# A change to a kernel

A Trainium2 kernel in Tile for eight cores. Each change is traced through the code before it is run; then its result is given, and at the end why.

## The inputs

From the reference program:

~~~python
D_MODEL = 1024
BATCH = 1
SEQ = 256
DEPTH = 2
D_SSD = D_MODEL
SSD_HEADDIM = 64
SSD_HEADS = D_SSD // SSD_HEADDIM
SSD_GROUPS = 4
HEADS_PER_GROUP = SSD_HEADS // SSD_GROUPS
SSD_STATE = 128
CHUNK = 128
CONV_WIDTH = 3
CONV_XBC = D_SSD + 2 * SSD_GROUPS * SSD_STATE
D_SC = D_MODEL
SC_GROUPS = 16
D_MIX = D_SSD + D_SC
D_FF = ((8 * D_MODEL // 3 + 255) // 256) * 256
RMS_EPS = 1e-5
DT_MIN = 1e-3
DT_MAX = 1e-1
IN_COLS = D_SSD + CONV_XBC + 2 * SSD_HEADS + 3 * D_SC
SPLIT_POINTS = (D_SSD,
                D_SSD + CONV_XBC,
                D_SSD + CONV_XBC + SSD_HEADS,
                D_SSD + CONV_XBC + 2 * SSD_HEADS,
                D_SSD + CONV_XBC + 2 * SSD_HEADS + D_SC,
                D_SSD + CONV_XBC + 2 * SSD_HEADS + 2 * D_SC)
kernel_name = 'bidir_hybrid_ssd_shortconv_convffn'
_first_inputs = setup_float32
_narrow_inputs = setup_float32
~~~

The reference program's inputs, by name, type and shape, before any split over the cores:

~~~text
x: bfloat16 [1, 256, 1024]
w_in: bfloat16 [2, 1024, 6176]
conv_xbc_w: bfloat16 [2, 3, 2048]
conv_xbc_b: bfloat16 [2, 2048]
dt_bias_f: bfloat16 [2, 16]
dt_bias_b: bfloat16 [2, 16]
a_log_f: bfloat16 [2, 16]
a_log_b: bfloat16 [2, 16]
d_skip: bfloat16 [2, 16]
ssd_norm_w: bfloat16 [2, 1024]
sc_conv_w: bfloat16 [2, 3, 1024]
w_out: bfloat16 [2, 2048, 1024]
norm1_w: bfloat16 [2, 1024]
norm2_w: bfloat16 [2, 1024]
w_ffn_up: bfloat16 [2, 1024, 5632]
ffn_conv_w: bfloat16 [2, 3, 5632]
ffn_conv_b: bfloat16 [2, 5632]
w_ffn_down: bfloat16 [2, 2816, 1024]
final_norm_w: bfloat16 [1024]
~~~

## The kernel

This version passes the check below. Parts that the changes do not touch are left out, as marked.

~~~python
import numpy as np
import ml_dtypes
import concourse.bass as bass
import concourse.tile as tile
from concourse import mybir
F32 = mybir.dt.float32
BF = mybir.dt.bfloat16
ACT = mybir.ActivationFunctionType
OP = mybir.AluOpType
ALL8 = ("core_a", "core_b", "hbm")
L = 256
EPS = 1e-5
DFF = 2816
FC = 352
TW = (128, 128, 96)
LNEXP = "natural_log_exp_and_others"
EXPTANH = "exp_and_others"
SILU = "silu_and_others"
def input_shard_spec():
    return {
        "w_out": (None, None, ALL8),
        "w_ffn_down": (None, None, ALL8),
# ... lines 23 to 32 left out
def kernel(tc: tile.TileContext, ins: dict, outs: list) -> None:
# ... lines 34 to 45 left out
    ):
        def bank(name, dt=F32, w=512):
            return ps.tile([128, w], dt, name=name, tag="bank")
        xt = sb.tile([128, 2, 1024], BF, name="xt")
        eye = sb.tile([128, 128], BF, name="eye")
        nc.scalar.dma_start(out=eye[:], in_=eye_d[:])
        n1r = sb.tile([8, 128], BF, name="n1r")
# ... lines 53 to 57 left out
        cst = sb.tile([128, 512], BF, name="cst")
        ident = eye[:]
        upm, lom, aft, bef = [cst[:, 128 * i : 128 * i + 128] for i in range(4)]
        vr = sb.tile([8, 128], BF, name="vr")
        hr = sb.tile([2, 10], BF, name="hr")
        selt = sb.tile([128, 2, 256], BF, name="selt")
        def load_heads(eng, js):
            names = ("dt_bias_f", "dt_bias_b", "a_log_f", "a_log_b", "d_skip")
            for j in js:
                eng.dma_start(out=hr[:, 2 * j : 2 * j + 2], in_=ins[names[j]][:, :])
        load_heads(nc.gpsimd, (0, 1))
        R8 = sb.tile([8, 1216], BF, name="R8")
        ones_b = sb.tile([128, 256], BF, name="ones_b")
        nc.vector.memset(ones_b[:], 1.0)
        nc.vector.memset(R8[:, 384:512], 0.0)
        Rb = sb.tile([128, 384], BF, name="Rb")
        nc.vector.memset(Rb[:], 0.0)
        cw = ins["conv_xbc_w"].rearrange("l t c -> (l t) c")
        cb = ins["conv_xbc_b"]
        gp = nc.gpsimd.partition_id()
        for dst, src in ((R8[0:6], cw), (Rb[0:2], cb)):
            nc.gpsimd.dma_start(
                out=dst[:, 128:384].rearrange("r (j c) -> r j c", j=2),
                in_=src[:, 1024:2048].rearrange("r (j c) -> r j c", j=2)[:, :, bass.ds((gp // 2) * 128, 128)],
            )
        eps = sb.tile([128, 1], F32, name="eps")
        nc.vector.memset(eps[:], EPS)
        rawBC = sb.tile([128, 2, 258], BF, name="rawBC")
        xraw = sb.tile([128, 258], BF, name="xraw")
        ucv = sb.tile([128, 258], BF, name="ucv")
        rawF = [sb.tile([128, 2, 258], BF, name=f"rawF{t}") for t in range(3)]
        for t in (rawBC[:, :, ::257], xraw[:, ::257], ucv[:, ::257], *[r[:, :, ::257] for r in rawF]):
            nc.gpsimd.memset(t, 0.0)
        nc.gpsimd.affine_select(
            selt[:],
            ones_b[:].unsqueeze(1).broadcast_to([128, 2, 256]),
# ... lines 94 to 99 left out
        for i, (sgn, op) in enumerate(((1, OP.is_ge), (-1, OP.is_ge), (-1, OP.is_gt), (1, OP.is_gt))):
            nc.gpsimd.affine_select(
                cst[:, 128 * i : 128 * i + 128],
                ones_b[:, 0:128],
# ... lines 104 to 109 left out
        W = [{}, {}]
        def load(l, names, after=None):
            d = W[l]
            wi = w_in[l].rearrange("(k p) c -> p k c", p=128)
            offs = {
                "B": (sp // 2) * 128 + 2048,
                "C": (sp // 2) * 128 + 2560,
                "xs": sp * 128 + 1024,
                "z": sp * 128,
                "c": sp * 128 + 4128,
                "v": sp * 128 + 5152,
                "b": sp * 128 + 3104,
            }
            todo = []
            for name in names:
                name, _, part = name.partition(".")
                k0, k1 = map(int, part.split("-")) if part else (0, 8)
                ks = slice(k0, k1)
                if name == "dt":
                    t = sb.tile([128, 8, 32], BF, name=f"w_dt{l}")
                    todo.append((t[:], wi[:, :, 3072:3104]))
                elif name in offs:
                    t = d[name] if k0 else sb.tile([128, 8, 128], BF, name=f"w_{name}{l}")
                    todo.append((t[:, ks], wi[:, ks, bass.ds(offs[name], 128)]))
                elif name == "out":
                    t = sb.tile([128, 16, 128], BF, name=f"w_out{l}")
                    wo = ins["w_out"][l].rearrange("(k p) c -> p k c", p=128)
                    todo += [(t[:, 0:8], wo[:, 0:8]), (t[:, 8:16], wo[:, 8:16])]
                elif name in ("upg", "upu"):
                    g = int(name == "upu")
                    if "up" not in d:
                        d["up"] = sb.tile([128, 2, 8, FC], BF, name=f"w_up{l}")
                    t = d["up"]
                    wu = ins["w_ffn_up"][l].rearrange("(k p) c -> p k c", p=128)
                    todo.append((t[:, g, ks], wu[:, ks, bass.ds(sp * FC + g * DFF, FC)]))
                elif name == "dn":
                    t = sb.tile([128, 8, 3, 128], BF, name=f"w_dn{l}")
                    wd = ins["w_ffn_down"][l]
                    todo.append(
                        (
                            t[:, :, 0:2, :].rearrange("p r t c -> p r (t c)"),
                            wd.rearrange("(r f) c -> r (f c)", r=8)[:, 0 : 256 * 128].rearrange(
                                "r (p q) -> p r q", p=128
                            ),
                        )
                    )
                    todo.append((t[0:96, :, 2], wd.rearrange("(r f) c -> f r c", r=8)[256:352]))
                d[name] = t
            for dst, src in todo:
                i = nc.sync.dma_start(out=dst, in_=src)
                if after is not None:
                    tc.add_manual_dep(
                        i.ins,
                        after.ins.name,
                        mybir.DependencyInfo(mybir.DependencyClass.Sync, mybir.DependencyReason.DATA),
                        reason="weight load paced behind the exchanges",
                    )
                    after = None
        load(0, ("B",))
        load(0, ("dt",))
        load_heads(nc.sync, (2, 3, 4))
        load(0, ("C",))
        load(0, ("xs",))
        nc.sync.dma_start(out=R8[0:6, 0:128], in_=cw[:, bass.ds(sp * 128, 128)])
        nc.sync.dma_start(out=Rb[0:2, 0:128], in_=cb[:, bass.ds(sp * 128, 128)])
        load(0, ("z",))
        nc.sync.dma_start(out=vr[0:2, :], in_=ins["ssd_norm_w"][:, :])
        nc.sync.dma_start(out=R8[0:6, 384:512], in_=ins["sc_conv_w"].rearrange("l t c -> (l t) c"))
        load(0, ("c",))
        nc.sync.dma_start(out=vr[2:4, :], in_=ins["norm2_w"][:, :])
        def ffn_taps(r0, src):
            n = src.shape[0]
            nc.sync.dma_start(
                out=R8[r0 : r0 + n, 512:1216].rearrange("r (g c) -> r g c", g=2),
                in_=src.rearrange("r (g c) -> r g c", g=2)[:, :, bass.ds(sp * FC, FC)],
            )
        ffn_taps(0, ins["ffn_conv_w"].rearrange("l t c -> (l t) c"))
        load(0, ("v",))
        ffn_taps(6, ins["ffn_conv_b"])
        load(0, ("b", "out", "upg.0-2"))
        fwb = sb.tile([128, 128], BF, name="fwb")
        nc.gpsimd.dma_start(out=fwb[:], in_=ins["final_norm_w"][:].unsqueeze(0).broadcast_to([128, 128]))
        nc.gpsimd.dma_start(out=vr[4:6, :], in_=ins["norm1_w"][:, bass.ds(gp * 128, 128)])
        gpar = [sb.tile([128, 8, 2], F32, name=f"gpar{l}") for l in range(2)]
        ysc_g = [sb.tile([128, 2, 8, 128], BF, name="yscg")] * 2
        yss_g = [sb.tile([128, 2, 8, 128], BF, name="yssg")] * 2
        h_g = [sb.tile([128, 2, 8, 128], BF, name=f"hg{l}") for l in range(3)]
        hpar = [sb.tile([128, 8, 2], F32, name="hpar1") if l == 1 else sb.tile([8, L], BF, name=f"hpar{l}") for l in range(3)]
        act_g = [
            [sb.tile([TW[t], 8, L] if t < 2 else [TW[t], 2, 8, 128], BF, name=f"actg{t}") for t in range(3)]
        ] * 2
        fin_g = [sb.tile([128, 8, 128], BF, name=f"fin_g{c}") for c in range(2)]
        fin_s = [sb.tile([128, 8, 1], F32, name=f"fin_s{c}") for c in range(2)]
        shared = [*gpar, ysc_g[0], yss_g[0], *h_g, *hpar, *act_g[0], *fin_g, *fin_s]
        with tc.collective(replica_groups=groups, shared_outs=[t[:] for t in shared], sems=40) as cc:
            semi = iter(cc.sems)
            order = tc.manual_schedule()
            order.__enter__()
            dmy = pe.tile([128, 512], F32, name="dmy")
            def warm(n):
                for _ in range(n):
                    nc.tensor.matmul(dmy[:, 0:L], ones_b[:, 0:128], ones_b[:], start=True, stop=True)
            def gather(dst, src, pat="R p f -> S p R f"):
                s = next(semi)
                n = cc.remote_dma_broadcast_einops(dst, src, remote_sem=s, repeat=pat)
                cc.wait_inc(s, n, acquire=[dst])
            mk = sb.tile([1, 16], F32, name="mk")
            mki = iter(range(16))
            def mark():
                i = next(mki)
                return nc.gpsimd.memset(mk[:, i : i + 1], 0.0)
            def gather_row(dst, src):
                gather(dst, src, "R p f -> S (R p) f")
            def send_columns(p, sq, dst):
                for c in range(2):
                    nc.tensor.matmul(
                        p[:, c : c + 1], sq[:, 128 * c : 128 * c + 128], ones_b[:, 0:1], start=True, stop=True
                    )
                col = w2.tile([128, 2], F32, name="col", tag="col")
                i = nc.vector.tensor_copy(col[:], p[:, 0:2])
                gather(dst[:], col[:])
                return i
            def sumsq(name, src, dst_par):
                sq = w2.tile([128, L], BF, name=name + "_sq", tag="sq")
# ... lines 234 to 236 left out
                def send():
                    p = bank(name + "_sp")
                    if dst_par is hpar[1]:
                        return send_columns(p, sq, dst_par)
                    i = nc.tensor.matmul(p[:, 0:L], ones_b[:, 0:128], sq[:], start=True, stop=True)
                    row = w2.tile([1, L], BF, name=name + "_row", tag="row")
                    nc.vector.tensor_copy(row[:], p[0:1, 0:L])
                    gather_row(dst_par[:], row[:])
                    return i
                return send, isq
            def rstd_mm(name, par, lhs):
                p = bank(name + "_p")
                nc.tensor.matmul(p[:, 0:L], lhs, par[:], start=True, stop=True)
                return p
            def rstd_act(name, p, width, n=L):
                ln = w2.tile([128, 258], F32, name=name + "_ln", tag="rln")
                nc.scalar.activation(ln[:, 0:n], p[:, 0:n], ACT.Ln, scale=1.0 / width, bias=eps[:])
                r = w2.tile([128, 258], F32, name=name + "_r", tag="rr")
                nc.scalar.activation(r[:, 0:n], ln[:, 0:n], ACT.Exp, scale=-0.5)
                return r, ln
            vp = nc.vector.partition_id()
            warm(11)
            ss = sb.tile([128, 2], F32, name="ss")
            sqx = wk.tile([128, 1024], BF, name="sqx")
            nT = sb.tile([128, 8, L], BF, name="nT")
            pts = []
            for i in range(4):
# ... lines 264 to 273 left out
                if i == 0:
                    n1p = bank("n1p", BF, 128)
                    nc.tensor.transpose(n1p[:, 0:8], n1r[:], ident[0:8, 0:8])
                    n1w = sb.tile([128, 8], F32, name="n1w")
                    nc.vector.tensor_copy(n1w[:], n1p[:, 0:8])
                    for k in range(4):
                        nc.scalar.activation(
                            nT[:, k, 0:128], pt[:, 128 * k : 128 * k + 128], ACT.Copy, scale=n1w[:, k : k + 1]
                        )
                    nc.scalar.activation(sqx[:], xt[:, 1], ACT.Square, accum_out=ss[:, 1:2])
# ... lines 284 to 291 left out
            def col_rstd(tot):
                lss = w2.tile([128, 2], F32, name="lss", tag="lss")
                nc.scalar.activation(lss[:], tot, ACT.Ln, scale=1.0 / 1024, bias=eps[:])
                rs = w2.tile([128, 2], F32, name="rs", tag="rs")
                nc.scalar.activation(rs[:], lss[:], ACT.Exp, scale=-0.5)
                rsh = w2.tile([128, 2, 2], BF, name="rsh", tag="rsh")
                nc.vector.tensor_copy(rsh[:, 0], rs[:])
                nc.vector.tensor_tensor(rsh[:, 1], rs[:], rsh[:, 0], OP.subtract)
                return rs, rsh
            def rstd_spread(rsh):
                p = bank("rp")
                for c in range(2):
                    for i in range(2):
                        nc.tensor.matmul(
                            p[:, 128 * c : 128 * c + 128],
                            rsh[:, i, c : c + 1].broadcast_to([128, 128]),
                            ident,
                            start=i == 0,
                            stop=i == 1,
                        )
                return p
            rcol, rsh = col_rstd(ss[:])
            cvT = sb.tile([128, 4, 6], F32, name="cvT")
            fT = sb.tile([128, 2, 3, 8], F32, name="fT")
            dg = sb.tile([128, 2, 4, 3, 128], BF, name="dg")
            dI = sb.tile([128, 2, 2, 128], BF, name="dI")
            fdg = sb.tile([128, 2, 3, 3, 128], BF, name="fdg")
            def taps(dst, specs):
                p = bank("tp", BF, 64)
                for i, s in enumerate(specs):
                    n = s.shape[1]
                    nc.tensor.transpose(p[0:n, 8 * i : 8 * i + 6], s, ident[0:6, 0:6])
                nc.vector.tensor_copy(dst, p[:, 0 : 8 * len(specs)].rearrange("p (n f) -> p n f", f=8)[:, :, 0:6])
            def diag(eng, o, cols):
                n, m = cols.shape
                if eng is nc.gpsimd:
                    eng.tensor_tensor(
                        o,
                        ident[0:n, 0:n].unsqueeze(1).broadcast_to([n, m, n]),
# ... lines 331 to 333 left out
                else:
                    for i in range(m):
                        if eng is nc.scalar:
                            eng.activation(o[:, i], ident[0:n, 0:n], ACT.Copy, scale=cols[:, i : i + 1])
                        else:
                            eng.tensor_scalar(o[:, i], ident[0:n, 0:n], cols[:, i : i + 1], None, OP.mult)
            def make_dg(l, js, eng):
                for j in js:
                    diag(eng, dg[:, l, j], cvT[:, j, 3 * l : 3 * l + 3])
            def make_dI(l, eng):
                diag(eng, dI[:, l], dsk[:, l])
            def make_fdg(l, eng, gt):
                for g, t in gt:
                    n = TW[t]
                    diag(eng, fdg[0:n, g, t, :, 0:n], fT[0:n, g, t, 3 * l : 3 * l + 3])
            FG = [(0, 0), (1, 0), (1, 1), (1, 2)]
            pf = sb.tile([128, 6], F32, name="pf")
            h = sb.tile([128, L], F32, name="h0")
            def vec_params():
                p = bank("vp", BF, 16)
                nc.tensor.transpose(p[:, 0:6], vr[0:6], ident[0:6, 0:6])
                nc.vector.tensor_copy(pf[:], p[:, 0:6])
                nc.vector.tensor_scalar(pf[:, 0:2], pf[:, 0:2], 0.5, None, OP.mult)
                taps(cvT[:, 3:4], [R8[0:6, 384:512]])
                make_dg(0, (3,), nc.gpsimd)
            def ffn_params():
                p = bank("tpf", BF, 64)
                for g in range(2):
                    for t in range(3):
                        o = 512 + FC * g
                        s = R8[:, o + t : o + 256 : 2] if t < 2 else R8[:, o + 256 : o + 352]
                        nc.tensor.transpose(p[0 : TW[t], 24 * g + 8 * t : 24 * g + 8 * t + 8], s, ident[0:8, 0:8])
                pv = p[:, 0:48].rearrange("p (g t f) -> p g t f", g=2, t=3)
                nc.vector.tensor_copy(fT[:, :, 0:2], pv[:, :, 0:2])
                nc.vector.tensor_copy(fT[0:96, :, 2], pv[0:96, :, 2])
            def residual_input():
                p = bank("xsT", BF, 256)
                for c in range(2):
                    nc.tensor.transpose(p[:, 128 * c : 128 * c + 128], xs_sl[:, c], ident)
                return p
            for l in range(2):
                w = W[l]
                def nk(k, c=None, nT=nT, l=l):
                    if l == 0:
                        return nT[:, k] if c is None else nT[:, k, 128 * c : 128 * c + 128]
                    return nT[:, :, k] if c is None else nT[:, c, k]
                def proj(p, name, w=w, c=None):
                    for k in range(8):
                        nc.tensor.matmul(p, w[name][:, k], nk(k, c), start=k == 0, stop=k == 7)
                def two(t):
                    return t[:].rearrange("p (n f) -> p n f", n=2)
                pcv = [None, None]
                def bias_bc(j, pcv=pcv):
                    pcv[j] = bank("cBC")
                    nc.tensor.matmul(
                        pcv[j][:, 0:L], Rb[:, 128 + 128 * j : 256 + 128 * j], selt[:, l], start=True, stop=False
                    )
# ... lines 391 to 393 left out
                rstd = w2.tile([128, 258], F32, name="rstd", tag="rr")
                rsq = w2.tile([128, L], F32, name="rsq", tag="rsq")
# ... lines 396 to 400 left out
                def my_dt(c, pdt=pdt):
                    v = pdt[:, 32 * c : 32 * c + 32].rearrange("p (j h) -> p j h", j=2)
                    return v[:, :, bass.ds(vp * 2, 2)]
                def proj_dt(c, w=w):
                    for k in range(8):
                        nc.tensor.matmul(
                            pdt[:, 32 * c : 32 * c + 32], nk(k, c), w["dt"][:, k], start=k == 0, stop=k == 7
                        )
                if l == 0:
# ... lines 410 to 415 left out
                    hb = sb.tile([128, 2, 10], F32, name="hb")
                    nc.vector.tensor_copy(hb[:], hp[:, 0:20].rearrange("p (l c) -> p l c", l=2))
                    xb = wk.tile([128, 2, 4], F32, name="xb")
                    for c in range(2):
                        nc.vector.scalar_tensor_tensor(
# ... lines 421 to 424 left out
                            OP.mult,
                            OP.add,
                        )
                    taps(cvT[:, 1:3], [R8[0:6, 128:256], R8[0:6, 256:384]])
                    make_dg(0, (1, 2), nc.gpsimd)
                    nx = wk.tile([128, 2, 4], F32, name="nx")
                    nc.vector.scalar_tensor_tensor(nx[:], xb[:], -1.0, xb[:], OP.mult, OP.min)
                    nA = sb.tile([128, 2, 4], F32, name="nA")
# ... lines 433 to 435 left out
                else:
                    proj_dt(0)
                    send_sumsq()
                    proj(pB[:, 0:128], "B", c=0)
                    proj_dt(1)
                    proj(pB[:, 128:L], "B", c=1)
                    tot = wk.tile([128, 2], F32, name="tot")
                    nc.vector.tensor_reduce(
                        tot[:], hpar[1][:].rearrange("p r c -> p c r"), axis=mybir.AxisListType.X, op=OP.add
                    )
                    rcol, rsh = col_rstd(tot[:])
# ... lines 447 to 449 left out
                if l == 1:
                    xb = wk.tile([128, 2, 4], F32, name="xb")
                    for c in range(2):
                        nc.vector.scalar_tensor_tensor(
# ... lines 454 to 457 left out
                            OP.mult,
                            OP.add,
                        )
                    nx = wk.tile([128, 2, 4], F32, name="nx")
                    nc.vector.scalar_tensor_tensor(nx[:], xb[:], -1.0, xb[:], OP.mult, OP.min)
                ex = wk.tile([128, 2, 4], F32, name="ex")
                nc.scalar.activation(ex[:], nx[:], ACT.Exp)
                lg = wk.tile([128, 2, 4], F32, name="lg")
# ... lines 466 to 471 left out
                dt = wk.tile([128, 2, 4], F32, name="dt")
                nc.vector.scalar_tensor_tensor(dt[:], xb[:], 0.0, lg[:], OP.max, OP.add)
                av = wk.tile([128, 2, 4], BF, name="av")
                nc.vector.scalar_tensor_tensor(
                    av[:], dt[:], -1.0, nA[:, l].unsqueeze(1).broadcast_to([128, 2, 4]), OP.mult, OP.mult
                )
                aup = wk.tile([128, 2, 2, 2, 128], BF, name="aup")
                def mk_aup(g):
                    (nc.vector if g == 0 else nc.gpsimd).tensor_tensor(
                        aup[:, g],
                        (upm if g == 0 else lom).unsqueeze(1).unsqueeze(1).broadcast_to([128, 2, 2, 128]),
                        av[:, :, 2 * g : 2 * g + 2].rearrange("p c h -> p h c").unsqueeze(3).broadcast_to([128, 2, 2, 128]),
                        OP.mult,
                    )
# ... lines 486 to 488 left out
                dt8 = wk.tile([128, 2, 4], F32, name="dt8")
                nc.gpsimd.tensor_scalar(dt8[:], dt[:], 0.125, None, OP.mult)
                nc.vector.tensor_tensor(rawBC[:, 1, 1:257], pC[:, 0:L], rstd[:, 0:L], OP.mult)
                if l == 0:
                    dsk = sb.tile([128, 2, 2], F32, name="dsk")
                    nc.gpsimd.tensor_scalar(dsk[:], hb[:, :, 8:10], 0.5, None, OP.mult)
                    make_dI(0, nc.gpsimd)
                tBC = wk.tile([128, 2, L], F32, name="tBC")
                BC = wk.tile([128, 2, L], BF, name="BC")
                def conv_bc(j):
# ... lines 499 to 504 left out
                    if j == 1:
                        for g in range(2):
# ... lines 507 to 512 left out
                            )
                    nc.scalar.activation(tBC[:, j], o, ACT.Tanh, scale=0.5)
                if l == 0:
                    conv_bc(0)
                if l == 0:
                    taps(cvT[:, 0:1], [R8[0:6, 0:128]])
                    make_dg(0, (0,), nc.scalar)
                pxs = bank("pxs")
                proj(pxs[:, 0:L], "xs")
# ... lines 522 to 529 left out
                for j in range(2):
                    nc.vector.scalar_tensor_tensor(BC[:, j], tBC[:, j], 1.0, pcv[j][:, 0:L], OP.add, OP.mult)
                E = wk.tile([128, 3, 2, 2, 128], BF, name="E")
                def diag_decay(g):
                    v = bank("vd")
                    nc.tensor.matmul(v[:], aft if g == 0 else bef, aup[:, g], start=True, stop=True)
                    nc.scalar.activation(
                        E[:, g], v[:].rearrange("p (h c f) -> p h c f", h=2, c=2), ACT.Exp
                    )
                def off_decay():
                    v = bank("voff")
                    for g in range(2):
                        nc.tensor.matmul(
                            v[:, 256 * g : 256 * g + 256], ones_b[:, 0:128], aup[:, g, :, 1 - g], start=True, stop=True
                        )
                    return v
                def off_exp(v):
                    nc.scalar.activation(
                        E[:, 2].rearrange("p h c f -> p c h f"),
                        v[:].rearrange("p (c h f) -> p c h f", c=2, h=2),
                        ACT.Exp,
                    )
# ... lines 552 to 559 left out
                tx = wk.tile([128, 256], F32, name="tx")
                nc.scalar.activation(tx[:], pcx[:, 0:L], ACT.Tanh, scale=0.5)
                ea = wk.tile([128, 4], F32, name="ea")
                nc.scalar.activation(ea[:], pcv[1][:, L : L + 4], ACT.Exp)
                wo = wk.tile([128, 2, 2], F32, name="wo")
                for g in range(2):
                    nc.gpsimd.tensor_tensor(
                        wo[:, g], ea[:, 2 * g : 2 * g + 2], dt8[:, g, 2 * g : 2 * g + 2], OP.mult
                    )
                xk = wk.tile([128, 2, 128], BF, name="xk")
                nc.vector.scalar_tensor_tensor(
                    xk[:].rearrange("p c f -> p (c f)"), tx[:], 1.0, pcx[:, 0:L], OP.add, OP.mult
                )
                xd = wk.tile([128, 2, 2, 2, 64], BF, name="xd")
                for d in range(2):
                    nc.gpsimd.tensor_tensor(
                        xd[:, d],
                        xk[:].rearrange("p c (h f) -> p c h f", h=2),
# ... lines 578 to 580 left out
                xo = wk.tile([128, 2, 2, 64], BF, name="xo")
                nc.gpsimd.tensor_tensor(
                    xo[:],
                    xk[:].rearrange("p c (h f) -> p c h f", h=2),
# ... lines 585 to 596 left out
                scs = wk.tile([128, 3, 2, 128], BF, name="scs")
# ... lines 598 to 608 left out
                nc.scalar.copy(scs[:, 2], sc[:, 128:384].rearrange("p (c f) -> p c f", c=2))
                nc.scalar.activation(rsq[:], rstd[:, 0:L], ACT.Square)
                M = wk.tile([128, 3, 2, 2, 128], BF, name="M")
                for c in range(2):
                    nc.vector.tensor_tensor(
                        M[:, 0:2, :, c],
                        E[:, 0:2, :, c],
                        scs[:, 0:2, c].unsqueeze(2).broadcast_to([128, 2, 2, 128]),
                        OP.mult,
                    )
                zr = wk.tile([128, L], F32, name="zr")
                nc.vector.tensor_tensor(zr[:], pz[:, 0:L], rstd[:, 0:L], OP.mult)
                tz = wk.tile([128, L], F32, name="tz")
                nc.scalar.activation(tz[:], zr[:], ACT.Tanh, scale=0.5)
                nc.vector.tensor_tensor(
                    M[:, 2], E[:, 2], scs[:, 2].unsqueeze(1).broadcast_to([128, 2, 2, 128]), OP.mult
                )
                if l == 0:
                    xs_sl = wk.tile([128, 2, 128], BF, name="xs_sl")
                    nc.gpsimd.tensor_copy(xs_sl[:], xt[:, :, bass.ds(gp * 128, 128)])
                    ffn_params()
                    make_fdg(0, nc.gpsimd, FG[1:2])
                else:
                    make_fdg(1, nc.gpsimd, FG[2:])
                sz = wk.tile([128, L], F32, name="sz")
                nc.vector.scalar_tensor_tensor(sz[:], tz[:], 1.0, zr[:], OP.add, OP.mult)
                pc = bank("pc")
                def proj_c(ks, w=w):
                    for k in ks:
                        nc.tensor.matmul(pc[:, 0:L], w["c"][:, k], nk(k), start=k == 0, stop=k == 7)
                proj_c(range(5))
                y = bank("y")
                for hh in range(2):
                    for c in range(2):
                        o = y[64 * hh : 64 * hh + 64, 128 * c : 128 * c + 128]
                        q = 1 - c
                        nc.tensor.matmul(o, xk[:, c, 64 * hh : 64 * hh + 64], dI[:, l, hh], start=True, stop=False)
                        nc.tensor.matmul(o, xd[:, 0, c, hh], M[:, 0, hh, c], start=False, stop=False)
                        nc.tensor.matmul(o, xd[:, 1, c, hh], M[:, 1, hh, c], start=False, stop=False)
                        nc.tensor.matmul(o, xo[:, q, hh], M[:, 2, hh, q], start=False, stop=True)
                y2 = wk.tile([128, L], F32, name="y2")
                nc.vector.tensor_tensor(y2[:], y[:, 0:L], sz[:], OP.mult)
                yw = wk.tile([128, L], BF, name="yw")
                nc.vector.tensor_scalar(yw[:], y2[:], pf[:, l : l + 1], None, OP.mult)
                sq = w2.tile([128, L], BF, name="gsq", tag="sq")
                nc.scalar.activation(sq[:], y2[:], ACT.Square)
                nc.scalar.preload_act_table_set(LNEXP)
                proj_c(range(5, 8))
                pv = bank("pv")
                for k in range(8):
                    if k == 5:
                        pg = bank("pg")
                        send_columns(pg, sq, gpar[l])
                        for c in range(2):
                            gather(yss_g[l][:, c], yw[:, 128 * c : 128 * c + 128])
                    nc.tensor.matmul(pv[:, 0:L], w["v"][:, k], nk(k), start=k == 0, stop=k == 7)
                csb = wk.tile([128, L], BF, name="csb")
                nc.vector.tensor_tensor(csb[:], pc[:, 0:L], rsq[:], OP.mult)
                nc.vector.tensor_tensor(ucv[:, 1:257], pv[:, 0:L], csb[:], OP.mult)
                def group_rms(l=l):
                    gs = wk.tile([128, 2, 4], F32, name="gs")
                    nc.vector.tensor_reduce(
                        gs[:],
                        gpar[l][:].rearrange("p (g r) c -> p c g r", r=2),
                        axis=mybir.AxisListType.X,
                        op=OP.add,
                    )
                    gl = wk.tile([128, 8], F32, name="gl")
                    nc.scalar.activation(
                        gl[:], gs[:].rearrange("p c g -> p (c g)"), ACT.Ln, scale=1.0 / 1024, bias=eps[:]
                    )
                    gr = wk.tile([128, 8], BF, name="gr")
                    nc.scalar.activation(gr[:], gl[:], ACT.Exp, scale=-0.5)
                    return gr
                pb = [bank("pb0"), bank("pb1")]
                bsb = wk.tile([128, 2, 128], F32, name="bsb")
                def proj_b(c, ks, w=w):
                    for k in ks:
                        nc.tensor.matmul(pb[c][:, 0:128], w["b"][:, k], nk(k, c), start=k == 0, stop=k == 7)
                def scale_b(c):
                    hs = slice(128 * c, 128 * c + 128)
                    nc.vector.tensor_tensor(bsb[:, c], pb[c][:, 0:128], rstd[:, hs], OP.mult)
                def short_conv(c):
                    p = bank("csc")
                    for t in range(3):
                        nc.tensor.matmul(
                            p[:, 0:128], dg[:, l, 3, t], ucv[:, 128 * c + t : 128 * c + t + 128], start=t == 0, stop=t == 2
                        )
                    return p
                def send_ys(c, p):
                    ys = w2.tile([128, 128], BF, name="ys", tag="ys")
                    i = nc.vector.tensor_tensor(ys[:], p[:, 0:128], bsb[:, c], OP.mult)
                    gather(ysc_g[l][:, c], ys[:])
                    return i
                proj_b(0, range(8))
                proj_b(1, range(6))
                gr = group_rms()
                scale_b(0)
                pcs0 = short_conv(0)
                proj_b(1, range(6, 8))
                pcs1 = short_conv(1)
                def scaled(h, wcol):
                    t = wk.tile([128, L], F32, name="hsc")
                    nc.scalar.activation(t[:], h[:], ACT.Copy, scale=pf[:, wcol : wcol + 1])
                    return t
                def spread(o, c, g):
                    nc.tensor.matmul(
                        o, gr[:, 4 * c + g : 4 * c + g + 1].broadcast_to([128, 128]), ident, start=True, stop=True
                    )
                rg = wk.tile([128, 2, 3, 128], BF, name="rg")
                prg = [bank("prg0"), bank("prg1"), bank("prg2")]
                g0 = [prg[0][:, 0:128], prg[2][:, 384:512]]
                def spread_rest(c, parts):
                    p = prg[1 + c]
                    for g in range(1, 4):
                        spread(p[:, 128 * g - 128 : 128 * g], c, g)
                    if c == 1:
                        spread(g0[1], 1, 0)
                    for a, b in parts:
                        nc.scalar.copy(
                            rg[:, c, a:b], p[:, 128 * a : 128 * b].rearrange("p (g f) -> p g f", f=128)
                        )
                send_ys(0, pcs0)
                scale_b(1)
                spread(g0[0], 0, 0)
                spread_rest(0, ((0, 1), (1, 3)))
                spread_rest(1, ((0, 3),))
                yn = wk.tile([128, 2, 8, 128], BF, name="yn")
                def norm_y(c, gs):
                    for g in gs:
                        nc.vector.tensor_tensor(
                            yn[:, c, 2 * g : 2 * g + 2],
                            yss_g[l][:, c, 2 * g : 2 * g + 2],
                            (g0[c] if g == 0 else rg[:, c, g - 1]).unsqueeze(1).broadcast_to([128, 2, 128]),
                            OP.mult,
                        )
                norm_y(0, range(1))
                iys = send_ys(1, pcs1)
                load(l, ("upg.2-6",), iys)
                norm_y(0, range(1, 4))
                if l == 0:
                    h0p = residual_input()
                if l == 0:
                    nc.scalar.copy(h[:], h0p[:])
                hsc = scaled(h, 2 + l)
                if l == 0:
                    make_fdg(0, nc.scalar, FG[:1])
                    make_fdg(0, nc.gpsimd, FG[3:])
                def residual(pp, h, hsc, wcol, name, dst, par, each):
                    h2 = sb.tile([128, L], F32, name=name)
                    for c in range(2):
                        hs = slice(128 * c, 128 * c + 128)
                        hw = w2.tile([128, 128], BF, name=name + "w", tag="hw")
                        ihw = nc.vector.scalar_tensor_tensor(
                            hw[:], pp[c][:, 0:128], pf[:, wcol : wcol + 1], hsc[:, hs], OP.mult, OP.add
                        )
                        gather(dst[:, c], hw[:])
                        load(each[c][0], each[c][1:], ihw)
                        nc.vector.tensor_tensor(h2[:, hs], pp[c][:, 0:128], h[:, hs], OP.add)
                    send, isq = sumsq(name, h2, par)
                    return h2, send, isq
                po = [bank("po0"), bank("po1")]
                def outp(c, ks):
                    for k in ks:
                        src = yn[:, c, k % 8] if k < 8 else ysc_g[l][:, c, k % 8]
                        nc.tensor.matmul(
                            po[c][:, 0:128], w["out"][:, k], src, start=k == 0, stop=k == 15
                        )
                warm(2)
                def outp_all(c):
                    outp(c, range(16))
                norm_y(1, range(4))
                outp_all(0)
                outp_all(1)
                h, send_sumsq, _ = residual(po, h, hsc, 2 + l, f"hm{l}", h_g[l], hpar[2 * l], each=((l, "upg.6-8"), (l,)))
                if l == 0:
                    make_dI(1, nc.gpsimd)
                    make_dg(1, (1, 2, 0), nc.gpsimd)
                pu, pc2 = {}, {}
                if l == 0:
                    make_fdg(0, nc.scalar, FG[2:3])
                else:
                    hp2 = wk.tile([128, 2, L], BF, name="hp2")
                    nc.vector.tensor_copy(hp2[:, 0], h[:])
                    nc.vector.tensor_tensor(hp2[:, 1], h[:], hp2[:, 0], OP.subtract)
                def up(t, g, c=None, ks=range(8), w=w, l=l):
                    n = TW[t]
                    if not c and ks[0] == 0:
                        pu[t, g] = bank("pu")
                    o = pu[t, g][0:n, 0:L] if c is None else pu[t, g][0:n, 128 * c : 128 * c + 128]
                    for k in ks:
                        lhs = w["up"][:, g, k, t:256:2] if t < 2 else w["up"][:, g, k, 256:352]
                        rhs = h_g[l][:, :, k] if c is None else h_g[l][:, c, k]
                        nc.tensor.matmul(o, lhs, rhs, start=k == 0, stop=k == 7)
                def ev(t, g):
                    n = TW[t]
                    nc.vector.tensor_tensor(
                        rawF[t][0:n, g, 1:257], pu[t, g][0:n, 0:L], r2[0:n, 0:L], OP.mult
                    )
                def conv(t, g, l=l):
                    n = TW[t]
                    pc2[t, g] = bank("cu")
                    for k in range(3):
                        nc.tensor.matmul(
                            pc2[t, g][0:n, 0:L],
                            fdg[0:n, g, t, k, 0:n],
                            rawF[t][0:n, g, k : k + L],
                            start=k == 0,
                            stop=k == 2,
                        )
                cg = {}
                def conv_mid(t, l=l):
                    n = TW[t]
                    cg[t] = wk.tile([128, L], F32, name=f"cg{t}")
                    tap = fT[0:n, 0, t, 3 * l + 1 : 3 * l + 2]
                    nc.gpsimd.tensor_scalar(cg[t][0:n], rawF[t][0:n, 0, 1:257], tap, None, OP.mult)
                def conv_outer(t, k, l=l):
                    n = TW[t]
                    nc.vector.scalar_tensor_tensor(
                        cg[t][0:n],
                        rawF[t][0:n, 0, k : k + L],
                        fT[0:n, 0, t, 3 * l + k : 3 * l + k + 1],
                        cg[t][0:n],
                        OP.mult,
                        OP.add,
                    )
                def silu(t, l=l):
                    n = TW[t]
                    sg = w2.tile([128, L], F32, name="sg", tag="sg")
                    src = pc2[0, 0][0:n, 0:L] if t == 0 else cg[t][0:n]
                    nc.scalar.activation(sg[0:n], src, ACT.Silu, bias=fT[0:n, 0, t, 6 + l : 7 + l])
                    return sg
                def act(t, sg, l=l):
                    n = TW[t]
                    for c in range(2 if t == 2 else 1):
                        hs = slice(128 * c, 128 * c + 128) if t == 2 else slice(0, L)
                        at = w2.tile([128, L], BF, name="at", tag="at2" if t == 2 else "at")
                        iat = nc.vector.scalar_tensor_tensor(
                            at[0:n, hs],
                            (pch[c][0:n, 0:128] if t == 2 else pc2[t, 1][0:n, hs]),
                            fT[0:n, 1, t, 6 + l : 7 + l],
                            sg[0:n, hs],
                            OP.add,
                            OP.mult,
                        )
                        gather(act_g[l][t][:, c] if t == 2 else act_g[l][t][:], at[0:n, hs])
                    if l == 0 and t == 2:
                        load(1, ("C.0-7",), iat)
                    if l == 0 and t == 0:
                        load(1, ("B.4-8",), iat)
                        make_dg(1, (3,), nc.gpsimd)
                pd = []
                def down(t, c, rs=range(8), w=w, l=l, pd=pd):
                    for r in rs:
                        src = act_g[l][t][:, c, r] if t == 2 else act_g[l][t][:, r, 128 * c : 128 * c + 128]
                        wt = w["dn"][0 : TW[t], r, t]
                        lhs, rhs = (wt, src) if l == 0 else (src, wt)
                        nc.tensor.matmul(
                            pd[c][:, 0:128], lhs, rhs, start=l == 0 and t == 0 and r == 0, stop=t == 2 and r == 7
                        )
                def residual_in(c, pd=pd):
                    for i in range(2):
                        nc.tensor.matmul(
                            pd[c][:, 0:128], hp2[:, i, 128 * c : 128 * c + 128], ident, start=i == 0, stop=False
                        )
                puh, pch = [], []
                def up21(c, ks=range(8), w=w, l=l, puh=puh):
                    if ks[0] == 0:
                        puh.append(bank("puh"))
                    def mm(a, b, k, rhs):
                        nc.tensor.matmul(
                            puh[c][0:96, a:b], w["up"][:, 1, k, 256:352], rhs, start=k == 0, stop=k == 7
                        )
                    for k in ks:
                        if c == 0:
                            mm(0, 128, k, h_g[l][:, 0, k])
                        else:
                            mm(0, 126, k, h_g[l][:, 1, k, 2:128])
                    if c == 0 and ks[-1] == 7:
                        for k in range(8):
                            mm(128, 130, k, h_g[l][:, 1, k, 0:2])
                def ev21(c, puh=puh):
                    a, b = ((0, 130), (130, 256))[c]
                    nc.vector.tensor_tensor(
                        rawF[2][0:96, 1, 1 + a : 1 + b], puh[c][0:96, 0 : b - a], r2[0:96, a:b], OP.mult
                    )
                def conv21(c, pch=pch):
                    pch.append(bank("cuh"))
                    for k in range(3):
                        nc.tensor.matmul(
                            pch[c][0:96, 0:128],
                            fdg[0:96, 1, 2, k, 0:96],
                            rawF[2][0:96, 1, 128 * c + k : 128 * c + k + 128],
                            start=k == 0,
                            stop=k == 2,
                        )
                irow = send_sumsq()
                load(l, ("upu.0-4", "upu.4-8", "dn"), irow)
                if l == 0:
                    load(1, ("dt", "B.0-4"))
                for ks in (range(6), range(6, 8)):
                    for t in range(3):
                        up(t, 0, 0, ks)
                pr2 = rstd_mm(f"r2{l}", hpar[2 * l], ones_b[0:8, 0:128])
                r2, _ = rstd_act(f"r2{l}", pr2, 1024)
                nc.scalar.preload_act_table_set(SILU)
                up(0, 0, 1)
                up(1, 0, 1)
                ev(0, 0)
                ev(1, 0)
                conv_mid(1)
                up(0, 1, None, range(6))
                conv(0, 0)
                sg = silu(0)
                up(0, 1, None, range(6, 8))
                ev(0, 1)
                conv_outer(1, 0)
                conv_outer(1, 2)
                up(1, 1, None, range(6))
                conv(0, 1)
                act(0, sg)
                sg = silu(1)
                up(1, 1, None, range(6, 8))
                ev(1, 1)
                up(2, 0, 1)
                ev(2, 0)
                conv_mid(2)
                conv(1, 1)
                act(1, sg)
                if l == 0:
                    hsc = scaled(h, 5)
                up21(0, range(8))
                ev21(0)
                conv_outer(2, 0)
                up21(1)
                conv_outer(2, 2)
                sg = silu(2)
                ev21(1)
                pd += [bank("pd0"), bank("pd1")]
                if l == 1:
                    residual_in(0)
                    residual_in(1)
                conv21(0)
                down(0, 0)
                conv21(1)
                act(2, sg)
                nc.scalar.preload_act_table_set(LNEXP)
                for t, c in ((0, 1), (1, 0), (2, 0), (1, 1), (2, 1)):
                    down(t, c)
                if l == 0:
                    h, send_sumsq, isq = residual(
                        pd, h, hsc, 5, "hf0", h_g[2], hpar[1], each=((1, "C.7-8", "xs.0-1"), (1, "xs.1-3"))
                    )
                    load(1, ("xs.3-8", "z", "c", "v", "b", "out", "upg.0-2"), isq)
                    nT = h_g[2]
                    make_fdg(1, nc.gpsimd, FG[:2])
            res = xt
            ov = out[0].rearrange("(c p) d -> p c d", p=128)
            fr = wk.tile([128, 2], F32, name="fr_s")
            def fin_out(c):
                ot = w2.tile([128, 128], BF, name="ot", tag="ot")
                sqf = w2.tile([128, 128], BF, name="sqf", tag="sqf")
                fs = w2.tile([128, 1], F32, name="fs", tag="fs")
                nc.scalar.activation(sqf[:], pd[c][:, 0:128], ACT.Square, accum_out=fs[:])
                nc.vector.tensor_tensor(ot[:], pd[c][:, 0:128], fwb[:], OP.mult)
                gather(fin_s[c][:], fs[:])
                gather(fin_g[c][:], ot[:])
            def fin_rms(c):
                ft = w2.tile([128, 1], F32, name="ft", tag="ft")
                nc.vector.tensor_reduce(ft[:], fin_s[c][:, :, 0], axis=mybir.AxisListType.X, op=OP.add)
                fl = w2.tile([128, 1], F32, name="fl", tag="fl")
                nc.scalar.activation(fl[:], ft[:], ACT.Ln, scale=1.0 / 1024, bias=eps[:])
                nc.scalar.activation(fr[:, c : c + 1], fl[:], ACT.Exp, scale=-0.5)
            def fin_scale(c, n):
                g = fin_g[c][:].rearrange("p r f -> p (r f)")
                nc.vector.tensor_scalar(res[:, c, 0:n], g[:, 0:n], fr[:, c : c + 1], None, OP.mult)
                if n < 1024:
                    nc.scalar.activation(res[:, c, n:], g[:, n:], ACT.Copy, scale=fr[:, c : c + 1])
                (nc.sync if c == 0 else nc.scalar).dma_start(out=ov[:, c], in_=res[:, c])
            fin_out(0)
            fin_out(1)
            fin_rms(0)
            fin_rms(1)
            fin_scale(0, 1024)
            fin_scale(1, 704)
            order.__exit__(None, None, None)
~~~

## The check

Each version is built for the chip and then run in the instruction-level simulator with its race detector on. The run must end, and the outputs must be finite and agree with the reference within bounds. A version can fail by a data race, a semaphore race, a deadlock, NaN or inf, wrong values, a read of memory that it has not written, or a refusal by the build. The simulator fills memory that was never written with NaN and refuses most reads of bytes that still belong to an earlier tile. Tile gives a tile its slot at its first write; tiles of one tag take their slots in the order in which the code first writes them, while other ready work may be reordered; a deadlock over slots is found when the kernel is built. The race detector takes semaphore waits and drains, with what follows from them, as order. Queue order serves between TensorE's matmuls and transposes, except in the row-tile case below; on another engine it does not order a compute instruction's write after an earlier compute instruction's read, whatever the distance. It also counts as data races, when nothing orders them, two engines on one PSUM bank and 32-partition quadrant, reads included; two matmuls from different row tiles of one tiling mode into one bank and quadrant; and two Pool instructions in which different Q7 cores both read or both write the same 16 partitions, the cores being counted from each operand's start partition. A wait on an engine's compute instruction covers its earlier compute instructions. Most reads of SBUF or PSUM bytes last written under another tensor's name are refused, padding included.

## Change 1, to the kernel above

~~~diff
--- before.py
+++ after.py
@@ -780,7 +780,7 @@
                 norm_y(1, range(4))
                 outp_all(0)
                 outp_all(1)
-                h, send_sumsq, _ = residual(po, h, hsc, 2 + l, f"hm{l}", h_g[l], hpar[2 * l], each=((l, "upg.6-8"), (l,)))
+                h, send_sumsq, _ = residual(po, h, hsc, 2 + l, f"hm{l}", h_g[l], hpar[2 * l], each=((l, "upg.6-8"), (l, "upu.0-2")))
                 if l == 0:
                     make_dI(1, nc.gpsimd)
                     make_dg(1, (1, 2, 0), nc.gpsimd)
@@ -821,10 +821,13 @@
                     n = TW[t]
                     cg[t] = wk.tile([128, L], F32, name=f"cg{t}")
                     tap = fT[0:n, 0, t, 3 * l + 1 : 3 * l + 2]
-                    nc.gpsimd.tensor_scalar(cg[t][0:n], rawF[t][0:n, 0, 1:257], tap, None, OP.mult)
-                def conv_outer(t, k, l=l):
+                    if t == 1:
+                        nc.gpsimd.tensor_scalar(cg[t][0:n], rawF[t][0:n, 0, 1:257], tap, None, OP.mult)
+                    else:
+                        nc.scalar.activation(cg[t][0:n], rawF[t][0:n, 0, 1:257], ACT.Copy, scale=tap)
+                def conv_outer(t, k, eng=nc.vector, l=l):
                     n = TW[t]
-                    nc.vector.scalar_tensor_tensor(
+                    eng.scalar_tensor_tensor(
                         cg[t][0:n],
                         rawF[t][0:n, 0, k : k + L],
                         fT[0:n, 0, t, 3 * l + k : 3 * l + k + 1],
@@ -856,7 +859,6 @@
                         load(1, ("C.0-7",), iat)
                     if l == 0 and t == 0:
                         load(1, ("B.4-8",), iat)
-                        make_dg(1, (3,), nc.gpsimd)
                 pd = []
                 def down(t, c, rs=range(8), w=w, l=l, pd=pd):
                     for r in rs:
@@ -903,7 +905,7 @@
                             stop=k == 2,
                         )
                 irow = send_sumsq()
-                load(l, ("upu.0-4", "upu.4-8", "dn"), irow)
+                load(l, ("upu.2-6", "upu.6-8", "dn"), irow)
                 if l == 0:
                     load(1, ("dt", "B.0-4"))
                 for ks in (range(6), range(6, 8)):
@@ -917,13 +919,13 @@
                 ev(0, 0)
                 ev(1, 0)
                 conv_mid(1)
+                conv_outer(1, 0, nc.gpsimd)
                 up(0, 1, None, range(6))
                 conv(0, 0)
                 sg = silu(0)
                 up(0, 1, None, range(6, 8))
+                conv_outer(1, 2)
                 ev(0, 1)
-                conv_outer(1, 0)
-                conv_outer(1, 2)
                 up(1, 1, None, range(6))
                 conv(0, 1)
                 act(0, sg)
@@ -938,8 +940,8 @@
                 if l == 0:
                     hsc = scaled(h, 5)
                 up21(0, range(8))
+                conv_outer(2, 0)
                 ev21(0)
-                conv_outer(2, 0)
                 up21(1)
                 conv_outer(2, 2)
                 sg = silu(2)
@@ -961,6 +963,7 @@
                     )
                     load(1, ("xs.3-8", "z", "c", "v", "b", "out", "upg.0-2"), isq)
                     nT = h_g[2]
+                    make_dg(1, (3,), nc.gpsimd)
                     make_fdg(1, nc.gpsimd, FG[:2])
             res = xt
             ov = out[0].rearrange("(c p) d -> p c d", p=128)
~~~

### Trace

1. Hunks in the diff's order.
 - `residual(...)`: `each[1]` goes from `(l,)` to `(l, "upu.0-2")`. One more sync DMA into `w_up{l}`, g=1, k 0 and 1, tied to the second `ihw`.
 - `conv_mid`: t=1 stays on Pool. t=2 becomes a ScalarE Copy with `scale=tap` into `cg[2][0:96]`.
 - `conv_outer`: gains `eng=nc.vector` in front of `l=l`.
 - `act`: `make_dg(1, (3,), nc.gpsimd)` is removed. It writes `dg[:, 1, 3]`.
 - `load(l, ("upu.2-6", "upu.6-8", "dn"), irow)` replaces the 0-4 and 4-8 pieces.
 - `conv_outer(1, 0, nc.gpsimd)` is placed after `conv_mid(1)`. `conv_outer(1, 2)` on VectorE moves ahead of `ev(0, 1)`.
 - `conv_outer(2, 0)` moves ahead of `ev21(0)`.
 - `make_dg(1, (3,), nc.gpsimd)` reappears after `nT = h_g[2]` in layer 0.
 No tile, bank or tag is added.

2. Are all eight k slices of `upu` still written once? In `load`, "upu.0-2" partitions into name "upu" and part "0-2", so `ks = slice(0, 2)` and `g = 1`. The line `if "up" not in d` finds the tile made by "upg.0-2", which was loaded in the prologue for layer 0 and at the end of layer 0 for layer 1. The destination is `t[:, 1, 0:2]` with source `wu[:, 0:2, ...]` at column `sp * FC + DFF`. The three pieces cover 0..1, 2..5 and 6..7, which is 8. The first g=1 reader is `up(0, 1, None, range(6))`, later in the code than all three writes. The slices are disjoint from the g=0 bytes being read. Coverage is complete.

3. Can the new DMA block the sync queue? The queue holds "upg.6-8" after `ihw` of c=0, "upu.0-2" after `ihw` of c=1, then "upu.2-6" after `irow`. `ihw` of c=1 needs `pp[1]` and `hsc`, neither of which comes from those loads. `irow` is the row-sum matmul in `send`, since `hpar[2 * l]` is never `hpar[1]`; it needs `h2`, written by VectorE after `ihw`. The waits therefore come in producer order. In layer 1 the call is the same with `W[1]`. The second call of `residual`, for hf0, passes its own `each` and is untouched. For `each[1] = (l,)` the old call had an empty `todo`; now `after` is used once and set to None. No cycle.

4. Does `conv_outer`'s new parameter shift any argument? The calls are `(1, 0, nc.gpsimd)`, `(1, 2)`, `(2, 0)` and `(2, 2)`. None passes `l` by position, so `l` keeps its default from the loop pass. Closed by those four lines.

5. Are the Pool instruction's operands legal? in0 is `rawF[1][0:128, 0, 0:256]` (bf16, SBUF), the scalar is `fT[0:128, 0, 1, 3l]` (fp32 `[128, 1]`, SBUF), and in1 and out are `cg[1]` (fp32, SBUF). None is in PSUM, which the Trainium skill's PSUM page denies GpSimd. `fT` was filled by `ffn_params`, called in layer 0 before this point. Pool already takes a pointer scalar in `conv_mid`, and `xd` and `wo` are two-input Pool operations. Whether the builder takes `scalar_tensor_tensor` on Pool is not settled by a printed line. The Trainium skill describes this engine as running software kernels and names no bar on the operation. This remains an open uncertainty, not a finding.

6. Can the two Pool instructions on `cg[1]` race? `conv_mid(1)` writes partitions 0..127, and `conv_outer(1, 0)` reads and rewrites the same ones. The GPSIMD page of the Trainium skill warns about a Pool read of partitions that a different core wrote. All operands start at partition 0, so core k handles 16k..16k+15 in both instructions. The dependency on one tile is also tracked by Tile. VectorE's `conv_outer(1, 2)` then reads and writes `cg[1]`, a cross-engine dependency that Tile gives a wait. `silu(1)` reads after it on ScalarE. The sum is tap 1, then tap 0, then tap 2, the same order as before.

7. Are the bytes ready, pads included? For k=0 the operand is columns 0..255 of `rawF[1]`; column 0 is zeroed by `memset` on `[:, :, ::257]` and 1..255 come from `ev(1, 0)`. For k=2 it is columns 2..257, the last being the other pad. `ev(1, 0)` stands before `conv_mid(1)`. In layer 1, `ev(1, 0)` rewrites `rawF[1]` g=0 while Pool now has one more layer 0 read of it; the access history covers it, because that read comes earlier in the code and the tile is one object. Written and ordered.

8. Can VectorE stall for ever by placing `conv_outer(1, 2)` before `ev(0, 1)`? It waits for Pool's `conv_outer(1, 0)`, which needs `conv_mid(1)`, which needs `ev(1, 0)`, earlier on VectorE. `ev(0, 1)` releases `pu[0, 1]`'s bank later, so a bank request on TensorE may wait longer. Before that release VectorE needs only Pool work, and that work needs no later matmul. `conv(0, 1)` needs `ev(0, 1)`, still ahead of it. The calls to `bank` and their first writes keep their order: "pu" for (0,1), "cu" for (0,0), "pu" for (1,1), "cu" for (0,1). Delay only.

9. Is the ScalarE form of `conv_mid(2)` sound? Input `rawF[2][0:96, 0, 1:257]` is written by `ev(2, 0)` on the line before. `tap` is `[96, 1]` fp32 at column `3 * l + 1`, below 8. `ACT.Copy` with a column `scale` is the form of `scaled`. The active set is SILU; the ScalarE page of the Trainium skill says cheap functions such as copy are in every set, so no wrong table applies. ScalarE runs `silu(1)` before it and `hsc` after it. `silu(1)` waits for `conv_outer(1, 2)`, an earlier VectorE instruction. `ev(2, 0)` does not wait for this Copy, so there is no loop.

10. Swap of `conv_outer(2, 0)` and `ev21(0)`: the first reads `rawF[2]` at g=0 and the second writes it at g=1. `cg[2]` comes from the ScalarE Copy of step 9, which depends on VectorE through `ev(2, 0)`. `puh[0]` is held slightly longer, since its release now also waits for `conv_outer(2, 0)` and that Copy. `conv_outer(2, 2)` precedes `silu(2)`, so all three taps are in.

11. Does moving `make_dg(1, (3,), ...)` leave a reader ahead of its writer? It writes `dg[:, 1, 3]` from `cvT[:, 3, 3:6]`, filled in `vec_params`. Layer 0 `short_conv` reads `dg[:, 0, 3]` only. The index `l = 1` first appears in layer 1's `short_conv`, after the new place at the end of layer 0. `diag` is partly left out, but its Pool branch receives the same arguments as before.

12. Does removing Pool work take away an order on which remote writes rely? `act_g` is reused in layer 1. A peer's layer 0 `down` matmuls must finish first; they feed `hw`, the gather into `h_g[2]`, then layer 1's projections and finally `at`. This chain runs through TensorE and VectorE and the arrival waits, not through `conv_mid(2)` or `dg`. The sends in `act` depend on `iat` data as before, and the number of gathers and of `cc.sems` taken is unchanged.

13. Weighing: no certain fault has appeared. The riskiest new access is Pool's in-place `conv_outer(1, 0, nc.gpsimd)` on `cg[1]`, closed by Tile's wait between the two Pool instructions and by the later VectorE and ScalarE accesses being tracked on the same tile. The residual doubt is a build refusal of that operation on Pool. The forecast is that the version passes.

Verdict before the run: it passes the check (chance of passing: 82 in 100).

### Result

The version was refused by the build.

~~~text
ValueError: I-736: Engine Pool is invalid for TensorScalarPtr instruction. Must be DVE. A scalar_tensor_tensor runs only on the Vector engine (DVE), and the compiler refuses the program. Use nc.vector.scalar_tensor_tensor
~~~

## Trying a fix

Message I-736 refuses a `scalar_tensor_tensor` (TensorScalarPtr) on Pool, as only the Vector engine runs it. The changed `conv_outer` issues `eng.scalar_tensor_tensor`, and the added call `conv_outer(1, 0, nc.gpsimd)` makes `eng` Pool. Step 5 of the trace left exactly this open as unsettled. The other three calls take the default `nc.vector`, and every other printed use names VectorE. A repair can still compute tap 0 on Pool with forms that the kernel already issues there: a `tensor_scalar` product, then a two-input `tensor_tensor` add into `cg[1]`. The product needs fp32 scratch. `tz`, `[128, L]` in F32, has its last reader in the `sz` line, so writing to it adds no tile. Changing only the engine at the call would also build, but would drop the move of tap 0 to Pool.

~~~diff
--- before.py
+++ after.py
@@ -828,5 +828,10 @@
                 def conv_outer(t, k, eng=nc.vector, l=l):
                     n = TW[t]
-                    eng.scalar_tensor_tensor(
+                    if eng is nc.gpsimd:
+                        tap = fT[0:n, 0, t, 3 * l + k : 3 * l + k + 1]
+                        eng.tensor_scalar(tz[0:n], rawF[t][0:n, 0, k : k + L], tap, None, OP.mult)
+                        eng.tensor_tensor(cg[t][0:n], cg[t][0:n], tz[0:n], OP.add)
+                        return
+                    nc.vector.scalar_tensor_tensor(
                         cg[t][0:n],
                         rawF[t][0:n, 0, k : k + L],
~~~

Pool now receives only a multiply by a pointer scalar and an add, both on SBUF operands starting at partition 0, so each Q7 core keeps its own partitions. The sum keeps its order. Reusing `tz` lengthens its life: the next layer's Tanh must wait for Pool's add, which comes earlier and depends on nothing later. No space is added. What remains is a fault behind the refusal, in the moved loads or the changed order; this weighs modestly against passing. Chance of passing: 85 in 100.

The patched version passed the check.

The build now accepts the version and the check passes, so the patch cures the fault; it was not run on a chip. It keeps tap 0 on Pool, as two instructions instead of one, and holds `tz` longer. The forecast's "the next layer's Tanh must wait for Pool's add" rests on the slot count of `wk`, which no printed line gives. That "changing only the engine at the call would also build" was not run.

## Why change 1 failed

The operation and the engine alone decide the case: shapes, dtypes and memories of the operands play no part. The rule comes from the build's message. Before the change, `conv_outer` named `nc.vector` itself, so no call could send its fused multiply and add elsewhere. The multiply by a pointer scalar in `conv_mid` and the two-input `xd` are separate instructions that Pool does accept.

On a chip. The build refuses this version, so no program exists and nothing reaches a chip.

The trace in hindsight. Step 5 asked the right question and left it open, with `conv_mid`, `xd` and `wo` as support. Those are `tensor_scalar` and `tensor_tensor`, different instructions from the one moved. Step 13 named the refusal as the residual doubt, yet the forecast gave 82 in 100.

The printed code gave a hint, not a proof: every printed `scalar_tensor_tensor` in the kernel is on `nc.vector`, while Pool's printed compute work is `tensor_scalar`, `tensor_tensor`, `tensor_copy`, `memset` and `affine_select`. The helpers `diag` and `mk_aup`, which can run on Pool or on another engine, both use `tensor_tensor` when they run on Pool.

The refusal came before any run, so the passing run of the patched version is the first test of the rest. That version keeps the split loads, the ScalarE `conv_mid(2)`, the moved `make_dg` and the new places of the `conv_outer` calls. Its pass agrees with steps 2, 8, 9, 10 and 11. Tile's tracking of the one tile, which step 6 also names, carries over to the Pool `tensor_tensor` that updates `cg[1]` in place and orders it after the earlier Pool write; equal start partitions only keep different Q7 cores off the same partitions. The in-place instruction that step 6 weighed never ran.

To carry over. When a change moves an instruction to another engine, check that the exact operation is accepted there. Legal operands, or related operations such as `tensor_scalar` and `tensor_tensor` on Pool, do not show that `scalar_tensor_tensor` is.
